# A change to a kernel

A Trainium2 kernel in Tile. Each change is traced through the code before it is run; then its result is given, and at the end why.

## The inputs

From the reference program:

~~~python
D_MODEL = 1024
BATCH = 1
SEQ = 256
DEPTH = 2
N_MIXERS = 2
SSM_EXPAND = 2
D_INNER = SSM_EXPAND * D_MODEL
HEAD_DIM = 64
N_SSM_HEADS = D_INNER // HEAD_DIM
N_GROUPS = 4
HEADS_PER_GROUP = N_SSM_HEADS // N_GROUPS
D_STATE = 128
SSM_CONV = 4
CONV_DIM = D_INNER + 2 * N_GROUPS * D_STATE
IN_PROJ_DIM = 2 * D_INNER + 2 * N_GROUPS * D_STATE + N_SSM_HEADS
CHUNK = 128
CF_KERNEL = 31
N_MEM = 256
XA_HEADS = 4
XA_HEAD_DIM = D_MODEL // XA_HEADS
D_FF = 2816
FFN_CONV = 3
EPS = 1e-6
kernel_name = "hybrid_ssd_conformer_memxattn_convffn"
_first_inputs = setup_inputs
_narrow_inputs = setup_inputs
~~~

The reference program's inputs, by name, type and shape:

~~~text
x: float32 [1, 256, 1024]
mem: float32 [1, 256, 1024]
norm_g: float32 [2, 6, 1024]
ssm_in_w: float32 [1, 1024, 5152]
ssm_conv_w: float32 [1, 4, 3072]
ssm_conv_b: float32 [1, 3072]
ssm_dt_bias: float32 [1, 32]
ssm_A_log: float32 [1, 32]
ssm_D: float32 [1, 32]
ssm_norm_g: float32 [1, 2048]
ssm_out_w: float32 [1, 2048, 1024]
cf_pw1_w: float32 [1, 1024, 2048]
cf_pw1_b: float32 [1, 2048]
cf_dw_w: float32 [1, 31, 1024]
cf_dw_b: float32 [1, 1024]
cf_ln_g: float32 [1, 1024]
cf_ln_b: float32 [1, 1024]
cf_pw2_w: float32 [1, 1024, 1024]
cf_pw2_b: float32 [1, 1024]
xa_mem_g: float32 [2, 1024]
xa_q_w: float32 [2, 1024, 1024]
xa_kv_w: float32 [2, 1024, 2048]
xa_o_w: float32 [2, 1024, 1024]
ffn_in_w: float32 [2, 1024, 5632]
ffn_conv_w: float32 [2, 3, 5632]
ffn_conv_b: float32 [2, 5632]
ffn_out_w: float32 [2, 2816, 1024]
~~~

## The kernel

This version passes the check below.

~~~python
from contextlib import ExitStack
import concourse.bass as bass
import concourse.tile as tile
from concourse import mybir
from concourse.masks import make_identity
from concourse._compat import with_exitstack
F32 = mybir.dt.float32
F32R = mybir.dt.float32r
BF16 = mybir.dt.bfloat16
AF = mybir.ActivationFunctionType
ALU = mybir.AluOpType
AX = mybir.AxisListType
PSUM = bass.MemoryType.PSUM
DRAM = bass.MemoryType.DRAM
P = 128
D = 1024
KT = D // P
T = 256
TT = T // P
DIN = 2048
NH = 32
HD = 64
G = 4
HG = 8
DS = 128
CK = 31
XH = 4
DFF = 2816
FT = DFF // P
EPS = 1e-6
U = 1024
_COLS = [
    ("sconv_w", 4 * 24), ("sconv_b", 24), ("snorm", 16), ("sD", 16),
    ("pw1_b", 16), ("dw_w", 8 * CK), ("dw_b", 8), ("ln_g", 8), ("ln_b", 8),
    ("fconv_w", 2 * 44 * 3), ("fconv_b", 2 * 44),
]
_OFF = {}
_n = 0
for _name, _w in _COLS:
    _OFF[_name] = _n
    _n += _w
NPP = _n
def _plan():
    p = [("B", i) for i in range(G)] + [("C", i) for i in range(G)]
    for i in range(16):
        p += [("xs", i), ("z", i)]
    def run(name, a, b):
        p.extend((name, i) for i in range(a, b))
    run("sout", 0, 16)
    run("k0", 0, 8)
    run("v0", 0, 8)
    run("q0", 0, 8)
    run("o0", 0, 8)
    run("k1", 0, 3)
    run("fi0", 0, 2 * FT)
    run("fo0", 0, FT)
    run("k1", 3, 6)
    run("k1", 6, 8)
    run("v1", 0, 2)
    run("pw1", 0, 16)
    run("v1", 2, 6)
    run("pw2", 0, 8)
    run("v1", 6, 8)
    run("q1", 0, 8)
    run("o1", 0, 8)
    run("fi1", 0, 2 * FT)
    run("fo1", 0, FT)
    return p
PLAN = _plan()
NU = len(PLAN)
NB = 6
NRAW = 4
PLAIN = ("pw1",)
AHEAD = 1
NPOOL = 12
PETAPS = {7: [NPOOL] + list(range(CK - 10, CK))}
NEAR = 6
HOLD = 4
@with_exitstack
def trunk_kernel(ctx: ExitStack, tc: tile.TileContext, x, mem, ws, wdt, pp, hp, gains, memg, pw2b, out):
    nc = tc.nc
    cpool = ctx.enter_context(tc.tile_pool(name="cpool", bufs=1))
    stream = ctx.enter_context(tc.tile_pool(name="stream", bufs=NB))
    big = ctx.enter_context(tc.tile_pool(name="big", bufs=6))
    gpool = ctx.enter_context(tc.tile_pool(name="gpool", bufs=2))
    small = ctx.enter_context(tc.tile_pool(name="small", bufs=4))
    dram = ctx.enter_context(tc.tile_pool(name="dram", bufs=1, space=DRAM))
    ps_mm = ctx.enter_context(tc.tile_pool(name="ps_mm", bufs=4, space=PSUM))
    ps_acc = ctx.enter_context(tc.tile_pool(name="ps_acc", bufs=4, space=PSUM))
    def pmm(name):
        return ps_mm.tile([P, 512], F32, tag="mm", name=name)
    def pacc(name):
        return ps_acc.tile([P, 512], F32, tag="acc", name=name)
    def big_r(name):
        return big.tile([P, 4096], F32R, tag="big", name=name)
    def big_f(name):
        return big.tile([P, 4096], F32, tag="big", name=name)
    xt = [cpool.tile([P, D], F32, tag=f"x{t}", name=f"x{t}") for t in range(TT)]
    nc.sync.dma_start(out=xt[0], in_=x[0:P, :])
    nhalf = cpool.tile([P, 8], F32, tag="nhalf", name="nhalf")
    nc.gpsimd.memset(nhalf, -0.5)
    gq = {}
    def load_gain(key, row, after=None):
        g_t = gpool.tile([P, D], F32, tag="gain", name=f"g_{key}")
        if after is not None:
            nc.gpsimd.tensor_copy(out=g_t[:, 0:1], in_=after)
        nc.sync.dma_start(out=g_t, in_=row.partition_broadcast(P))
        gq[key] = g_t
    load_gain("00", gains[0, 0])
    nc.sync.dma_start(out=xt[1], in_=x[P : 2 * P, :])
    wdt_t = stream.tile([P, U], F32, tag="raw", name="wdt_t", bufs=NRAW)[:, : KT * NH].rearrange("p (k c) -> p k c", k=KT)
    nc.sync.dma_start(out=wdt_t, in_=wdt)
    hp_t = cpool.tile([P, 2 * NH], F32, tag="hp", name="hp_t")
    nc.sync.dma_start(out=hp_t, in_=hp.partition_broadcast(P))
    ppt = cpool.tile([P, NPP], F32, tag="pp", name="ppt")
    nc.sync.dma_start(out=ppt, in_=pp)
    def col(name, i):
        o = _OFF[name] + i
        return ppt[:, o : o + 1]
    ident = cpool.tile([P, P], F32, tag="ident", name="ident")
    make_identity(nc, ident)
    tri = cpool.tile([P, P], F32, tag="tri", name="tri")
    nc.gpsimd.memset(tri, 1.0)
    nc.gpsimd.affine_select(out=tri, in_=tri, pattern=[[1, P]], compare_op=ALU.is_ge, fill=0.0, base=0, channel_multiplier=-1)
    trs = cpool.tile([P, P], F32, tag="trs", name="trs")
    nc.vector.tensor_scalar(out=trs, in0=tri, scalar1=-1.0, scalar2=1.0, op0=ALU.mult, op1=ALU.add)
    ones = cpool.tile([P, P], F32, tag="ones", name="ones")
    nc.vector.memset(ones, 1.0)
    mones = cpool.tile([P, P], F32, tag="mones", name="mones")
    nc.vector.memset(mones, 1.0 / D)
    junk = cpool.tile([P, D], BF16, tag="junk", name="junk")
    raws, halves = {}, {}
    state = {"raw": 0, "split": 0, "use": 0, "first": False, "behind": ()}
    def need_raw(i):
        while state["raw"] <= min(i, NU - 1):
            j = state["raw"]
            r = stream.tile([P, U], F32, tag="raw", name=f"raw{j}", bufs=NRAW)
            nc.sync.dma_start(out=r, in_=ws[j])
            raws[j] = r
            state["raw"] += 1
    def need_split(i):
        while state["split"] <= min(i, NU - 1):
            j = state["split"]
            need_raw(j)
            r = raws.pop(j)
            if PLAN[j][0] in PLAIN:
                halves[j] = (r,)
                state["split"] += 1
                continue
            hi = stream.tile([P, U], F32R, tag="hi", name=f"hi{j}")
            lo = stream.tile([P, U], F32R, tag="lo", name=f"lo{j}")
            with ExitStack() as es:
                for ins in state["behind"]:
                    es.enter_context(tc.issue_after(ins.ins))
                state["behind"] = ()
                if state["first"]:
                    es.enter_context(tc.high_priority())
                split_to(hi, lo, r)
            halves[j] = (hi, lo)
            state["split"] += 1
    kept = {}
    def keep(name, idx):
        kept[name, idx] = take(name, idx)
    def take(name, idx):
        if (name, idx) in kept:
            return kept.pop((name, idx))
        j = state["use"]
        assert PLAN[j] == (name, idx), (PLAN[j], name, idx)
        need_split(j + AHEAD)
        need_raw(j + AHEAD + NRAW)
        state["use"] += 1
        return halves.pop(j)
    def fm_plain(name, idx, act):
        ps = pmm(f"ps_{name}_{idx}")[:, :T]
        w = take(name, idx)[0].rearrange("p (k c) -> p k c", k=KT)
        for k in range(KT):
            nc.tensor.matmul(ps, lhsT=w[:, k], rhs=act[:, k], start=(k == 0), stop=(k == KT - 1))
        tick()
        return ps
    def fm_tile(hl_, act, o):
        hi, lo = (a.rearrange("p (k c) -> p k c", k=KT) for a in hl_)
        ah, al = act
        for k in range(KT):
            nc.tensor.matmul(o, lhsT=hi[:, k], rhs=al[:, k], start=(k == 0), stop=False)
            nc.tensor.matmul(o, lhsT=hi[:, k], rhs=ah[:, k], start=False, stop=False)
            nc.tensor.matmul(o, lhsT=lo[:, k], rhs=ah[:, k], start=False, stop=(k == KT - 1))
    def fm(name, idx, act):
        ps = pmm(f"ps_{name}_{idx}")[:, :T]
        fm_tile(take(name, idx), act, ps)
        tick()
        return ps
    def tm_part(hl_, k, act, accs, t, first, last, hs=(0, 1)):
        hi, lo = hl_
        ah, al = act
        tok = slice(t * P, (t + 1) * P)
        sa, sl = ah(k)[:, tok], al(k)[:, tok]
        for h in hs:
            o = accs[t][h]
            cs = slice(h * 512, (h + 1) * 512)
            nc.tensor.matmul(o, lhsT=sl, rhs=hi[:, cs], start=first, stop=False)
            nc.tensor.matmul(o, lhsT=sa, rhs=lo[:, cs], start=False, stop=False)
            nc.tensor.matmul(o, lhsT=sa, rhs=hi[:, cs], start=False, stop=last)
    def tm(name, n, act, done, hold=HOLD, hooks={}):
        accs = [[pacc(f"a_{name}_{t}_{h}") for h in range(2)] for t in range(TT)]
        for i in range(n - hold):
            if i in hooks:
                hooks[i]()
            u = take(name, i)
            for t in range(TT):
                tm_part(u, i, act, accs, t, i == 0, i == n - 1)
            tick()
        tail = []
        for t in range(TT):
            if t == 0:
                for i in range(n - hold, n):
                    tail.append(take(name, i))
                    tm_part(tail[i - n + hold], i, act, accs, t, i == 0, i == n - 1)
            else:
                for h in range(2):
                    for i in range(n - hold, n):
                        tm_part(tail[i - n + hold], i, act, accs, t, i == 0, i == n - 1, (h,))
                        if i % 2:
                            tick()
            done(t, accs[t])
    clock = {"now": 0, "made": 0}
    pending = []
    def later(n, fn, *args):
        clock["made"] += 1
        pending.append((clock["now"] + n, clock["made"], fn, args))
    def tick():
        clock["now"] += 1
        run_due(clock["now"])
    def run_due(until):
        while True:
            due = sorted(((e[0], e[1], e) for e in pending if e[0] <= until), key=lambda z: z[:2])
            if not due:
                return
            e = due[0][2]
            pending.remove(e)
            e[2](*e[3])
    def rsqrt_col(o, a):
        nc.gpsimd.tensor_tensor(out=o, in0=a, in1=nhalf[:, : a.shape[-1]], op=ALU.pow)
    def split_to(hi, lo, src):
        return (
            nc.scalar.copy(out=hi, in_=src),
            nc.vector.tensor_tensor(out=lo, in0=src, in1=hi, op=ALU.subtract),
        )
    def hl_views(tile_r):
        v = tile_r.rearrange("p (s k c) -> p s k c", s=2, k=KT)
        return v[:, 0], v[:, 1]
    def square_sum(src, name):
        ss = small.tile([P, 2], F32, tag="ss", name=f"ss_{name}")
        for h in range(2):
            nc.scalar.activation(out=junk[:, h * 512 : (h + 1) * 512], in_=src[h], func=AF.Square, scale=1.0 / 32.0, accum_out=ss[:, h : h + 1])
        return ss
    def halves_of(a):
        return [a[:, h * 512 : (h + 1) * 512] for h in range(2)]
    def mean_rsqrt(src, name, tag="rstd", bufs=4):
        ss = square_sum(halves_of(src), name)
        r = small.tile([P, 1], F32, tag=tag, name=f"r_{name}", bufs=bufs)
        nc.vector.tensor_scalar(out=r, in0=ss[:, 0:1], scalar1=ss[:, 1:2], scalar2=EPS, op0=ALU.add, op1=ALU.add)
        rsqrt_col(r, r)
        return r
    def norm(src, gain, name, xn=None):
        r = mean_rsqrt(src, name)
        if xn is None:
            xn = gpool.tile([P, D], F32, tag="xn", name=f"xn_{name}")
        for o, i, g in zip(halves_of(xn), halves_of(src), halves_of(gain)):
            nc.vector.scalar_tensor_tensor(out=o, in0=i, scalar=r, in1=g, op0=ALU.mult, op1=ALU.mult)
        return xn
    def turn(xn, hl_, t, name):
        tok = slice(t * P, (t + 1) * P)
        for h in range(2):
            pt = pmm(f"pt_{name}_{h}")
            for k in range(4):
                nc.tensor.transpose(out=pt[:, k * P : (k + 1) * P], in_=xn[:, h * 512 + k * P : h * 512 + (k + 1) * P], identity=ident)
            ksl = slice(4 * h, 4 * h + 4)
            if not isinstance(hl_, (tuple, list)):
                half = pt.rearrange("p (k c) -> p k c", k=4)
                last = (nc.scalar.copy(out=hl_[:, ksl, tok], in_=half),)
                continue
            last = split_to(hl_[0][:, ksl, tok], hl_[1][:, ksl, tok], pt.rearrange("p (k c) -> p k c", k=4))
        return last
    def post(t, f, gain, name, r1=None, bias=None):
        if bias is not None:
            for o, b in zip(f, halves_of(bias)):
                nc.vector.tensor_tensor(out=o, in0=o, in1=b, op=ALU.add)
        fg = gpool.tile([P, D], F32, tag="xn", name=f"fg_{name}_{t}")
        ss = square_sum(f, f"p{name}_{t}")
        for o, i, g in zip(halves_of(fg), f, halves_of(gain)):
            nc.vector.tensor_tensor(out=o, in0=i, in1=g, op=ALU.mult)
        r = small.tile([P, 1], F32, tag="rstd", name=f"pr_{name}_{t}")
        if r1 is None:
            nc.vector.tensor_scalar(out=r, in0=ss[:, 0:1], scalar1=ss[:, 1:2], scalar2=EPS, op0=ALU.add, op1=ALU.add)
            rsqrt_col(r, r)
        else:
            nc.vector.tensor_scalar(out=r, in0=ss[:, 0:1], scalar1=ss[:, 1:2], scalar2=r1, op0=ALU.add, op1=ALU.mult)
            nc.vector.tensor_scalar(out=r, in0=r, scalar1=r1, scalar2=EPS, op0=ALU.mult, op1=ALU.add)
            rsqrt_col(r, r)
            nc.vector.tensor_tensor(out=r, in0=r, in1=r1, op=ALU.mult)
        for o, xh in zip(halves_of(fg), halves_of(xt[t])):
            nc.vector.scalar_tensor_tensor(out=xh, in0=o, scalar=r, in1=xh, op0=ALU.mult, op1=ALU.add)
        return fg
    class Step:
        def __init__(self, name, gains_, attn=False, **kw):
            self.name, self.gains, self.kw, self.xn, self.attn, self.r = name, gains_, kw, [], attn, []
            self.r1 = kw.pop("r1", None)
        def done(self, t, accs):
            r1 = None if self.r1 is None else self.r1[:, t : t + 1]
            with tc.high_priority():
                xn = post(t, accs, gq[self.gains[0]], self.name, r1=r1, **self.kw)
                if self.attn:
                    for o, i, g in zip(halves_of(xn), halves_of(xt[t]), halves_of(gq[self.gains[1]])):
                        nc.vector.tensor_tensor(out=o, in0=i, in1=g, op=ALU.mult)
                else:
                    norm(xt[t], gq[self.gains[1]], f"{self.name}_{t}", xn)
                self.xn.append(xn)
            if self.attn:
                self.r.append(mean_rsqrt(xt[t], f"{self.name}_{t}", tag="ra", bufs=2))
        def start(self, fills, hl_):
            for f in fills[:1]:
                f()
            with tc.high_priority():
                turn(self.xn[0], hl_, 0, f"{self.name}_0")
            for f in fills[1:]:
                f()
            with tc.high_priority():
                state["behind"] = turn(self.xn[1], hl_, 1, f"{self.name}_1")
    hs = hl_views(big_r("hT_s"))
    xns = [norm(xt[t], gq["00"], f"s_{t}") for t in range(TT)]
    for t in range(TT):
        turn(xns[t], hs, t, f"s_{t}")
    def cut(tile_, *widths):
        o, got = 0, []
        for w in widths:
            got.append(tile_[:, o : o + w])
            o += w
        assert o <= 4096, o
        return got
    BT, CT, Btok, dtv, csn, dta, wend, tmpa, tmpb, tmpc, cv2, *sl1 = cut(
        big_f("sc1"), G * T, G * T, G * P, 64, 64, 64, 32, 64, 64, 64, T, *[P] * 6)
    BT, CT, Btok = (a.rearrange("p (g c) -> p g c", g=G) for a in (BT, CT, Btok))
    mt0, *xs_slots = cut(big_f("sc2"), 2560, *[T] * 6)
    mt1, *sl3 = cut(big_f("sc3"), 2560, *[T] * 6)
    mt_slots = [mt0, mt1]
    xd_slots = xs_slots[4:6] + sl3[0:1]
    sz_slots, cv_slots = sl3[1:4], sl3[4:6] + [cv2]
    xw_slots, prev_slots = sl1[0:3], sl1[3:6]
    dtr, csr = xs_slots[3][:NH], xs_slots[2][:64, :P]
    dth = stream.tile([P, U], F32R, tag="hi", name="dth").rearrange("p (k c) -> p k c", k=KT)
    dtl = stream.tile([P, U], F32R, tag="lo", name="dtl").rearrange("p (k c) -> p k c", k=KT)
    nc.vector.memset(dth.bitcast(F32), 0.0)
    nc.vector.memset(dtl.bitcast(F32), 0.0)
    split_to(dth[:, :, :NH], dtl[:, :, :NH], wdt_t)
    pdt = pmm("pdt")[:, :T]
    fm_tile((dth.rearrange("p k c -> p (k c)"), dtl.rearrange("p k c -> p (k c)")), hs, pdt)
    nc.scalar.copy(out=dtr, in_=pdt[:NH])
    aneg = hp_t[:, NH : 2 * NH]
    nc.scalar.activation(out=aneg, in_=aneg, func=AF.Exp)
    cs_d = dram.tile([64, P], F32, tag="cs_d", name="cs_d")
    def dt_turn():
        ptd = pmm("ptd")
        for c in range(2):
            nc.tensor.transpose(out=ptd[:, c * NH : (c + 1) * NH], in_=dtr[:, c * P : (c + 1) * P], identity=ident[:NH, :NH])
        two = lambda a: a.rearrange("p (c h) -> p c h", c=2)
        bias2 = hp_t[:, 0:NH].unsqueeze(1).broadcast_to([P, 2, NH])
        v = dtv
        nc.vector.tensor_tensor(out=two(v), in0=two(ptd[:, : 2 * NH]), in1=bias2, op=ALU.add)
        nc.vector.scalar_tensor_tensor(out=tmpa, in0=v, scalar=-1.0, in1=v, op0=ALU.mult, op1=ALU.min)
        nc.scalar.activation(out=tmpa, in_=tmpa, func=AF.Exp)
        nc.vector.tensor_scalar(out=tmpb, in0=tmpa, scalar1=2.0, scalar2=None, op0=ALU.add)
        nc.vector.reciprocal(out=tmpb, in_=tmpb)
        nc.vector.tensor_tensor(out=tmpa, in0=tmpa, in1=tmpb, op=ALU.mult)
        nc.vector.tensor_tensor(out=tmpb, in0=tmpa, in1=tmpa, op=ALU.mult)
        nc.vector.tensor_scalar(out=tmpc, in0=tmpb, scalar1=2.0 / 17.0, scalar2=None, op0=ALU.mult)
        for n in (15, 13, 11, 9, 7, 5, 3):
            nc.vector.scalar_tensor_tensor(out=tmpc, in0=tmpc, scalar=2.0 / n, in1=tmpb, op0=ALU.add, op1=ALU.mult)
        nc.vector.scalar_tensor_tensor(out=tmpc, in0=tmpc, scalar=2.0, in1=tmpa, op0=ALU.add, op1=ALU.mult)
        nc.vector.scalar_tensor_tensor(out=dtv, in0=v, scalar=0.0, in1=tmpc, op0=ALU.max, op1=ALU.add)
        nc.vector.scalar_tensor_tensor(out=two(dta), in0=two(dtv), scalar=-1.0, in1=aneg.unsqueeze(1).broadcast_to([P, 2, NH]), op0=ALU.mult, op1=ALU.mult)
    def dt_sums():
        pcs = pmm("pcs")
        nc.tensor.matmul(pcs[:64, 128:256], lhsT=dta, rhs=tri, start=True, stop=True)
        nc.tensor.matmul(pcs[:, 0:64], lhsT=tri, rhs=dta, start=True, stop=True)
        nc.tensor.matmul(pcs[:, 64:96], lhsT=trs, rhs=dta[:, 0:NH], start=True, stop=True)
        nc.vector.tensor_copy(out=csr, in_=pcs[:64, 128:256])
        nc.sync.dma_start(out=cs_d, in_=csr)
        nc.vector.tensor_copy(out=csn, in_=pcs[:, 0:64])
        nc.scalar.activation(out=wend, in_=pcs[:, 64:96], func=AF.Exp)
        nc.vector.tensor_tensor(out=wend, in0=wend, in1=dtv[:, 0:NH], op=ALU.mult)
    later(1, dt_turn)
    later(6, dt_sums)
    later(7, lambda: prep_load(0))
    later(9, lambda: prep(0))
    conv_n = [0]
    def conv4(ps, ct, out_ap):
        acc = cv_slots[conv_n[0] % 3]
        conv_n[0] += 1
        nc.scalar.activation(out=acc, in_=ps, func=AF.Identity, scale=col("sconv_w", 4 * ct + 3), bias=col("sconv_b", ct))
        for s in (1, 2, 3):
            nc.vector.scalar_tensor_tensor(out=acc[:, s:], in0=ps[:, : T - s], scalar=col("sconv_w", 4 * ct + 3 - s), in1=acc[:, s:], op0=ALU.mult, op1=ALU.add)
        nc.scalar.activation(out=out_ap, in_=acc, func=AF.Silu)
    grp = {}
    def prep_load(g):
        slot = mt_slots[g % 2]
        mts = []
        for c in range(2):
            mt = slot[:, c * 1024 : (c + 1) * 1024]
            nc.sync.dma_start(out=mt, in_=cs_d[c * NH + g * HG : c * NH + (g + 1) * HG, :].rearrange("h i -> (h i)").partition_broadcast(P))
            mts.append(mt.rearrange("p (h i) -> p h i", h=HG))
        E3 = slot[:, 2048:].rearrange("p (q i) -> p q i", q=4)
        src = cs_d[NH + g * HG : NH + (g + 1) * HG, :].rearrange("(q two) i -> two q i", two=2)
        for half in range(2):
            nc.sync.dma_start(out=E3[half * 64 : (half + 1) * 64], in_=src[half].partition_broadcast(64))
        grp[g] = (mts, E3)
    def prep(g):
        mts, E3 = grp[g]
        slot = mt_slots[g % 2]
        for c in range(2):
            for h in range(HG):
                j = c * NH + g * HG + h
                nc.vector.tensor_scalar(out=mts[c][:, h], in0=mts[c][:, h], scalar1=csn[:, j : j + 1], scalar2=0.0, op0=ALU.subtract, op1=ALU.min)
        nc.scalar.activation(out=slot, in_=slot, func=AF.Exp)
        pcb = pmm(f"pcb{g}")
        for c in range(2):
            cc = slice(c * P, (c + 1) * P)
            nc.tensor.matmul(pcb[:, cc], lhsT=BT[:, g, cc], rhs=CT[:, g, cc], start=True, stop=True)
        nc.tensor.transpose(out=pcb[:, T : T + P], in_=BT[:, g, :P], identity=ident)
        nc.scalar.copy(out=Btok[:, g], in_=pcb[:, T : T + P])
        cbm = small.tile([P, 2, P], F32, tag="w1", name=f"cbm{g}")
        nc.vector.tensor_tensor(out=cbm, in0=pcb[:, :T].rearrange("p (c i) -> p c i", c=2), in1=tri.unsqueeze(1).broadcast_to([P, 2, P]), op=ALU.mult)
        for c in range(2):
            nc.vector.tensor_tensor(out=mts[c], in0=mts[c], in1=cbm[:, c].unsqueeze(1).broadcast_to([P, HG, P]), op=ALU.mult)
    yg = [hl_views(big_r("yg0")), hl_views(big_r("yg1"))]
    def yh(k):
        return yg[k // 8][0][:, k % 8]
    def yl(k):
        return yg[k // 8][1][:, k % 8]
    sums = {}
    tiles = {}
    def x_turn(ft):
        xs, xd, xw = xs_slots[ft % 4], xd_slots[ft % 3], xw_slots[ft % 3]
        pt = (pmm if ft == 15 else pacc)(f"ptx{ft}")
        for c in range(2):
            nc.tensor.transpose(out=pt[:, c * P : (c + 1) * P], in_=xs[:, c * P : (c + 1) * P], identity=ident)
        he = lambda a: a.rearrange("p (h e) -> p h e", h=2)
        for c in range(2):
            h0 = c * NH + 2 * ft
            cc = slice(c * P, (c + 1) * P)
            nc.vector.tensor_tensor(out=he(xd[:, cc]), in0=he(pt[:, cc]), in1=dtv[:, h0 : h0 + 2].unsqueeze(2).broadcast_to([P, 2, HD]), op=ALU.mult)
        for h in range(2):
            hc_ = slice(h * HD, (h + 1) * HD)
            nc.scalar.activation(out=xw[:, hc_], in_=pt[:, hc_], func=AF.Copy, scale=wend[:, 2 * ft + h : 2 * ft + h + 1])
        tiles[ft] = pt
    def y_diag(ft):
        g, q = ft // 4, ft % 4
        xd, pt = xd_slots[ft % 3], tiles[ft]
        mts = grp[g][0]
        nc.tensor.matmul(pt[:, T : T + P], lhsT=Btok[:, g], rhs=xw_slots[ft % 3], start=True, stop=True)
        py = (pmm if ft >= 14 else pacc)(f"py{ft}")
        for hf in range(2):
            for c in range(2):
                nc.tensor.matmul(
                    py[hf * HD : (hf + 1) * HD, c * P : (c + 1) * P], lhsT=xd[:, c * P + hf * HD : c * P + (hf + 1) * HD],
                    rhs=mts[c][:, 2 * q + hf], start=True, stop=True)
        nc.scalar.copy(out=prev_slots[ft % 3], in_=pt[:, T : T + P])
        tiles[ft] = py
    def y_off(ft):
        g, q = ft // 4, ft % 4
        py, E3 = tiles.pop(ft), grp[g][1]
        nc.tensor.matmul(py[:, T : T + P], lhsT=prev_slots[ft % 3], rhs=CT[:, g, P:], start=True, stop=True)
        yt = small.tile([P, T], F32, tag="w1", name=f"yt{ft}")
        y2 = small.tile([P, P], F32, tag="w1", name=f"y2{ft}")
        nc.vector.scalar_tensor_tensor(out=yt, in0=xs_slots[ft % 4], scalar=col("sD", ft), in1=py[:, :T], op0=ALU.mult, op1=ALU.add)
        nc.vector.tensor_tensor(out=y2, in0=py[:, T : T + P], in1=E3[:, q], op=ALU.mult)
        nc.vector.tensor_tensor(out=yt[:, P:], in0=yt[:, P:], in1=y2, op=ALU.add)
        nc.vector.tensor_tensor(out=yt, in0=yt, in1=sz_slots[ft % 3], op=ALU.mult)
        sq = small.tile([P, T], F32, tag="w1" if ft else "mean", name=f"sq{ft}", bufs=None if ft else 1)
        nc.scalar.activation(out=sq, in_=yt, func=AF.Square)
        nc.scalar.activation(out=yh(ft), in_=yt, func=AF.Copy, scale=col("snorm", ft))
        nc.vector.scalar_tensor_tensor(out=yl(ft), in0=yt, scalar=col("snorm", ft), in1=yh(ft), op0=ALU.mult, op1=ALU.subtract)
        if ft == 0:
            sums["sq"] = sq
        else:
            nc.gpsimd.tensor_tensor(out=sums["sq"], in0=sums["sq"], in1=sq, op=ALU.add)
    for nm, dst, c0 in (("B", BT, 16), ("C", CT, 20)):
        for i in range(G):
            conv4(fm(nm, i, hs), c0 + i, dst[:, i])
    for ft in range(16):
        if ft % 4 == 0 and ft < 12:
            later(4, prep_load, ft // 4 + 1)
            later(6, prep, ft // 4 + 1)
        conv4(fm("xs", ft, hs), ft, xs_slots[ft % 4])
        later(1, x_turn, ft)
        later(3, y_diag, ft)
        later(4, y_off, ft)
        nc.scalar.activation(out=sz_slots[ft % 3], in_=fm("z", ft, hs), func=AF.Silu)
    load_gain("01", gains[0, 1], after=csn[:, 0:1])
    load_gain("02", gains[0, 2], after=csn[:, 0:1])
    r1 = small.tile([P, TT], F32, tag="r1", name="r1", bufs=1)
    def r1_done():
        psq = pmm("psq")
        for t in range(TT):
            nc.tensor.matmul(psq[:, t : t + 1], lhsT=sums["sq"][:, t * P : (t + 1) * P], rhs=ones[:, 0:1], start=True, stop=True)
        nc.vector.tensor_scalar(out=r1, in0=psq[:, :TT], scalar1=1.0 / DIN, scalar2=EPS, op0=ALU.mult, op1=ALU.add)
        rsqrt_col(r1, r1)
    later(6, r1_done)
    def load_mem(l, mv, after):
        gm = gpool.tile([P, D], F32, tag="mem", name=f"gm{l}", bufs=1)
        nc.gpsimd.tensor_copy(out=gm[:, 0:1], in_=after)
        nc.sync.dma_start(out=gm, in_=memg[l].partition_broadcast(P))
        for t in range(TT):
            m = gpool.tile([P, D], F32, tag="xn", name=f"mem{l}_{t}")
            nc.gpsimd.tensor_copy(out=m[:, 0:1], in_=after)
            nc.sync.dma_start(out=m, in_=mem[t * P : (t + 1) * P, :])
            later(2 + 2 * t, lambda t_, m_: later(2, turn, norm(m_, gm, f"m{l}_{t_}", m_), mv, t_, f"m{l}_{t_}"), t, m)
    def k_unit(l, i, mv, kv):
        split_to(kv[0][:, i], kv[1][:, i], fm(f"k{l}", i, mv))
    def v_views(l):
        v4 = big_r(f"v{l}").rearrange("p (s t c) -> p s t c", s=2, t=TT)
        return v4[:, 0], v4[:, 1]
    def v_chunk(l, i, mv, vv, between=None):
        ps = pmm(f"ps_v{l}_{i}")
        us = [[a.rearrange("p (k c) -> p k c", k=4) for a in take(f"v{l}", 2 * i + c)] for c in range(2)]
        for t in range(TT):
            tok = slice(t * P, (t + 1) * P)
            o = ps[:, t * T : (t + 1) * T]
            for k in range(KT):
                hi, lo = (a[:, k % 4] for a in us[k // 4])
                nc.tensor.matmul(o, lhsT=mv[1][:, k, tok], rhs=hi, start=(k == 0), stop=False)
                nc.tensor.matmul(o, lhsT=mv[0][:, k, tok], rhs=lo, start=False, stop=False)
                nc.tensor.matmul(o, lhsT=mv[0][:, k, tok], rhs=hi, start=False, stop=(k == KT - 1))
            tick()
            if t == 0 and between is not None:
                between()
        cs = slice(i * T, (i + 1) * T)
        split_to(vv[0][:, :, cs], vv[1][:, :, cs], ps.rearrange("p (t c) -> p t c", t=TT))
    mv0 = hl_views(big_r("memT0"))
    later(7, load_mem, 0, mv0, r1[:, 0:1])
    st_s = Step("s", ("01", "02"), attn=True, r1=r1)
    tm("sout", 16, (yh, yl), st_s.done)
    def attention(l, ha, rs, kv, vv, done, mid=None):
        qT = hl_views(big_r(f"qT{l}"))
        pvs = {}
        st = small.tile([P, XH, TT, 2], F32, tag="st", name=f"st{l}", bufs=1)
        rq = small.tile([P, 2, TT], F32, tag="rq", name=f"rq{l}", bufs=1)
        for t in range(TT):
            for s, f in ((0, 1.0 / 16.0), (1, -1.0 / 16.0)):
                nc.vector.tensor_scalar(out=rq[:, s, t : t + 1], in0=rs[t], scalar1=f, scalar2=None, op0=ALU.mult)
        late = {}
        def scores(h):
            ps = pmm(f"psc{l}_{h}")
            pv = pvs[h] = small.tile([P, TT, T], F32, tag="w2", name=f"pv{l}_{h}", bufs=3)
            for t in range(TT):
                o = ps[:, t * T : (t + 1) * T]
                tok = slice(t * P, (t + 1) * P)
                for k in range(2):
                    d = 2 * h + k
                    nc.tensor.matmul(o, lhsT=qT[1][:, d, tok], rhs=kv[0][:, d], start=(k == 0), stop=False)
                    nc.tensor.matmul(o, lhsT=qT[0][:, d, tok], rhs=kv[1][:, d], start=False, stop=False)
                    nc.tensor.matmul(o, lhsT=qT[0][:, d, tok], rhs=kv[0][:, d], start=False, stop=(k == 1))
            mx = st[:, h, :, 0]
            nc.vector.tensor_reduce(out=mx, in_=ps.rearrange("p (t c) -> p t c", t=TT), axis=AX.X, op=ALU.max)
            nc.vector.tensor_tensor(out=mx, in0=mx, in1=rq[:, 1], op=ALU.mult)
            for t in range(TT):
                nc.scalar.activation(out=pv[:, t], in_=ps[:, t * T : (t + 1) * T], func=AF.Exp, scale=rq[:, 0, t : t + 1], bias=st[:, h, t, 0:1], accum_out=st[:, h, t, 1:2])
            nc.vector.reciprocal(out=st[:, h, :, 1], in_=st[:, h, :, 1])
            for t in range(TT):
                nc.vector.tensor_scalar(out=pv[:, t], in0=pv[:, t], scalar1=st[:, h, t, 1:2], scalar2=None, op0=ALU.mult)
        def p_turn(h):
            if h == 0:
                late["p"] = big_r(f"ptr{l}").rearrange("p (h s m c) -> p h s m c", h=XH, s=2, m=2)
            ptv = late["p"]
            pt = pmm(f"ptp{l}_{h}")
            for m in range(2):
                for t in range(TT):
                    nc.tensor.transpose(out=pt[:, m * T + t * P : m * T + (t + 1) * P], in_=pvs[h][:, t, m * P : (m + 1) * P], identity=ident)
            split_to(ptv[:, h, 0], ptv[:, h, 1], pt.rearrange("p (m c) -> p m c", m=2))
        def values(h):
            if h == 0:
                late["o"] = hl_views(big_r(f"oT{l}"))
            oT, ptv = late["o"], late["p"]
            po = pmm(f"po{l}_{h}")
            for c in range(2):
                o = po[:, c * T : (c + 1) * T]
                cs = slice(h * T + c * P, h * T + (c + 1) * P)
                for m in range(2):
                    nc.tensor.matmul(o, lhsT=vv[0][:, m, cs], rhs=ptv[:, h, 1, m], start=(m == 0), stop=False)
                    nc.tensor.matmul(o, lhsT=vv[1][:, m, cs], rhs=ptv[:, h, 0, m], start=False, stop=False)
                    nc.tensor.matmul(o, lhsT=vv[0][:, m, cs], rhs=ptv[:, h, 0, m], start=False, stop=(m == 1))
            sl = slice(2 * h, 2 * h + 2)
            split_to(oT[0][:, sl], oT[1][:, sl], po.rearrange("p (k c) -> p k c", k=2))
        for i in range(KT):
            ps = fm(f"q{l}", i, ha)
            split_to(qT[0][:, i], qT[1][:, i], ps)
            if i % 2:
                later(1, scores, i // 2)
                later(3, p_turn, i // 2)
                later(4, values, i // 2)
        run_due(clock["now"])
        if mid is not None:
            mid()
        tm(f"o{l}", KT, (lambda k: late["o"][0][:, k], lambda k: late["o"][1][:, k]), done)
    def ffn(l, hf, done):
        hid = [hl_views(big_r(f"hid{l}_{i}")) for i in range(3)]
        for i in range(FT):
            acc = small.tile([P, 2, T], F32, tag="w2", name=f"facc{l}_{i}", bufs=3)
            for c in range(2):
                ct = l * 44 + c * FT + i
                u = fm(f"fi{l}", 2 * i + c, hf)
                nc.scalar.activation(out=acc[:, c], in_=u, func=AF.Identity, scale=col("fconv_w", 3 * ct + 2), bias=col("fconv_b", ct))
                for s in (1, 2):
                    nc.vector.scalar_tensor_tensor(out=acc[:, c, s:], in0=u[:, : T - s], scalar=col("fconv_w", 3 * ct + 2 - s), in1=acc[:, c, s:], op0=ALU.mult, op1=ALU.add)
            nc.scalar.activation(out=acc[:, 0], in_=acc[:, 0], func=AF.Silu)
            nc.vector.tensor_tensor(out=acc[:, 1], in0=acc[:, 0], in1=acc[:, 1], op=ALU.mult)
            split_to(hid[i // 8][0][:, i % 8], hid[i // 8][1][:, i % 8], acc[:, 1])
        tm(f"fo{l}", FT, (lambda k: hid[k // 8][0][:, k % 8], lambda k: hid[k // 8][1][:, k % 8]), done)
    ha0 = hl_views(big_r("hT_a0"))
    kv0 = hl_views(big_r("k0"))
    vv0 = v_views(0)
    st_s.start([lambda: [k_unit(0, i, mv0, kv0) for i in range(2)], lambda: [k_unit(0, i, mv0, kv0) for i in range(2, 8)], lambda: [v_chunk(0, i, mv0, vv0) for i in range(4)]], ha0)
    def gains_for(*keys):
        for k in keys:
            load_gain(k, gains[int(k[0]), int(k[1])])
    later(3, gains_for, "03", "04")
    st_a0 = Step("a0", ("03", "04"))
    mv1 = []
    def mem1():
        mv1.extend(hl_views(big_r("memT1")))
        load_mem(1, mv1, gq["04"][:, 0:1])
    attention(0, ha0, st_s.r, kv0, vv0, st_a0.done, mid=mem1)
    hf0 = hl_views(big_r("hT_f0"))
    kv1 = hl_views(big_r("k1"))
    st_a0.start([lambda: k_unit(1, 0, mv1, kv1), lambda: [k_unit(1, i, mv1, kv1) for i in (1, 2)]], hf0)
    st_f0 = Step("f0", ("05", "10"))
    later(4, gains_for, "05", "10")
    ffn(0, hf0, st_f0.done)
    hc_ = big_f("hT_c")
    hc = hc_[:, : KT * T].rearrange("p (k c) -> p k c", k=KT)
    qones = hc_[:, KT * T : KT * T + P]
    nc.gpsimd.memset(qones, 2.0 / D)
    st_f0.start([lambda: k_unit(1, 3, mv1, kv1), lambda: [k_unit(1, i, mv1, kv1) for i in (4, 5)]], hc)
    cc_ = big_f("cc")
    cin = cc_[:, : 8 * T].rearrange("p (k c) -> p k c", k=8)
    cout = cc_[:, 8 * T :].rearrange("p (k c) -> p k c", k=8)
    pbuf = big_f("pbuf").rearrange("p (k c) -> p k c", c=T)
    made = {"p": 0}
    def tap(i, s):
        return col("dw_w", i * CK + CK - 1 - s)
    def conv(i):
        acc = pacc(f"cacc{i}").rearrange("p (c t) -> p c t", c=2)
        on_pe = PETAPS.get(i, ())
        for n, s in enumerate(on_pe):
            nc.tensor.matmul(acc[:, 0, s:], lhsT=diag[i, s], rhs=cin[:, i, : T - s], start=(n == 0), stop=(n == len(on_pe) - 1))
        with tc.high_priority():
            for c in range(2):
                s = NPOOL + c
                if s not in on_pe:
                    nc.scalar.activation(out=acc[:, c, s:], in_=cin[:, i, : T - s], func=AF.Copy, scale=tap(i, s))
        for s in range(NPOOL + 2, CK):
            if s in on_pe:
                continue
            o = acc[:, (s - NPOOL) % 2, s:]
            nc.vector.scalar_tensor_tensor(out=o, in0=cin[:, i, : T - s], scalar=tap(i, s), in1=o, op0=ALU.mult, op1=ALU.add)
        sums = [cout[:, i]]
        nc.scalar.activation(out=cout[:, i], in_=cin[:, i], func=AF.Identity, scale=tap(i, 0), bias=col("dw_b", i))
        for s in range(1, NPOOL):
            q = pbuf[:, made["p"] % 16]
            made["p"] += 1
            nc.scalar.activation(out=q[:, s:], in_=cin[:, i, : T - s], func=AF.Copy, scale=tap(i, s))
            if s == 1:
                sums.append(q)
            else:
                o = sums[s % 2][:, s:]
                nc.gpsimd.tensor_tensor(out=o, in0=o, in1=q[:, s:], op=ALU.add)
        nc.gpsimd.tensor_tensor(out=cout[:, i, 1:], in0=cout[:, i, 1:], in1=sums[1][:, 1:], op=ALU.add)
        return i, acc
    def conv_sum(i, acc):
        for c in range(2):
            o = cout[:, i, NPOOL + c :]
            nc.vector.tensor_tensor(out=o, in0=o, in1=acc[:, c, NPOOL + c :], op=ALU.add)
    for k in (("k1", 6), ("k1", 7), ("v1", 0), ("v1", 1)):
        keep(*k)
    later(6, gains_for, "11", "12")
    diag = {}
    for i, taps in PETAPS.items():
        for s in taps:
            diag[i, s] = hc_[:, KT * T + (1 + len(diag)) * P :][:, :P]
            nc.scalar.activation(out=diag[i, s], in_=ident, func=AF.Copy, scale=tap(i, s))
    assert len(diag) < 16
    state["first"] = True
    parts = []
    for i in range(8):
        pa = fm_plain("pw1", 2 * i, hc)
        pg = fm_plain("pw1", 2 * i + 1, hc)
        sg = small.tile([P, T], F32, tag="w1", name=f"sg{i}")
        with tc.high_priority():
            nc.scalar.activation(out=sg, in_=pg, func=AF.Sigmoid, bias=col("pw1_b", 8 + i))
            nc.vector.scalar_tensor_tensor(out=cin[:, i], in0=pa, scalar=col("pw1_b", i), in1=sg, op0=ALU.add, op1=ALU.mult)
        parts.append(conv(i))
        if i:
            conv_sum(*parts[i - 1])
        if i == NEAR:
            near = pacc("near")[:, :T]
            for j in range(4):
                nc.tensor.matmul(near, lhsT=qones, rhs=cout[:, j], start=(j == 0), stop=(j == 3))
    conv_sum(*parts[7])
    def centre(tiles):
        for i in tiles:
            nc.vector.tensor_tensor(out=cout[:, i], in0=cout[:, i], in1=near, op=ALU.subtract)
    centre(range(8))
    vv1 = v_views(1)
    k_unit(1, 6, mv1, kv1)
    k_unit(1, 7, mv1, kv1)
    pmean = pacc("pmean")[:, :T]
    pgram = [pacc(f"pgram{t}")[:, :P] for t in range(TT)]
    def sums(tiles):
        for i in tiles:
            nc.tensor.matmul(pmean, lhsT=mones, rhs=cout[:, i], start=(i == 0), stop=(i == 7))
            for t in range(TT):
                ct = cout[:, i, t * P : (t + 1) * P]
                nc.tensor.matmul(pgram[t], lhsT=ct, rhs=ct, start=(i == 0), stop=(i == 7))
    sums(range(5))
    v_chunk(1, 0, mv1, vv1)
    sums(range(5, 8))
    nc.scalar.activation(out=junk[:, 0:1], in_=cout[:, 7, 0:1], func=AF.Silu)
    lr = small.tile([P, 2, TT], F32, tag="lr", name="lr", bufs=1)
    for t in range(TT):
        for c, (src, f) in enumerate(((pgram[t], 1.0 / D), (pmean[:, t * P : (t + 1) * P], 1.0))):
            dj = small.tile([P, P], F32, tag="w1", name=f"dj{t}{c}")
            nc.vector.scalar_tensor_tensor(out=dj, in0=src, scalar=f, in1=ident, op0=ALU.mult, op1=ALU.mult, accum_out=lr[:, c, t : t + 1])
    rs = small.tile([P, TT], F32, tag="lrs", name="rs", bufs=1)
    nc.vector.tensor_tensor(out=rs, in0=lr[:, 1], in1=lr[:, 1], op=ALU.mult)
    nc.vector.scalar_tensor_tensor(out=rs, in0=lr[:, 0], scalar=EPS, in1=rs, op0=ALU.add, op1=ALU.subtract)
    rsqrt_col(rs, rs)
    for i in range(8):
        nc.vector.tensor_tensor(out=cout[:, i], in0=cout[:, i], in1=pmean, op=ALU.subtract)
    prb = pacc("prb")
    def spread():
        for t in range(TT):
            nc.tensor.matmul(prb[:, t * P : (t + 1) * P], lhsT=rs[:, t : t + 1].broadcast_to([P, P]), rhs=ident, start=True, stop=True)
    state["first"] = False
    v_chunk(1, 1, mv1, vv1, spread)
    v_chunk(1, 2, mv1, vv1)
    yc = hl_views(big_r("yc"))
    for i in range(8):
        nc.vector.tensor_tensor(out=cout[:, i], in0=cout[:, i], in1=prb[:, :T], op=ALU.mult)
        nc.scalar.activation(out=cout[:, i], in_=cout[:, i], func=AF.Silu, scale=col("ln_g", i), bias=col("ln_b", i))
        split_to(yc[0][:, i], yc[1][:, i], cout[:, i])
    b2 = gpool.tile([P, D], F32, tag="mem", name="b2", bufs=1)
    nc.sync.dma_start(out=b2, in_=pw2b.partition_broadcast(P))
    st_c = Step("c", ("11", "12"), attn=True, bias=b2)
    tm("pw2", KT, (lambda k: yc[0][:, k], lambda k: yc[1][:, k]), st_c.done)
    ha1 = hl_views(big_r("hT_a1"))
    st_c.start([lambda: None, lambda: v_chunk(1, 3, mv1, vv1)], ha1)
    later(3, gains_for, "13", "14")
    st_a1 = Step("a1", ("13", "14"))
    attention(1, ha1, st_c.r, kv1, vv1, st_a1.done)
    hf1 = hl_views(big_r("hT_f1"))
    st_a1.start([], hf1)
    later(4, gains_for, "15")
    def done_f1(t, accs):
        post(t, accs, gq["15"], "f1")
        nc.sync.dma_start(out=out[t * P : (t + 1) * P, :], in_=xt[t])
    ffn(1, hf1, done_f1)
    assert not pending, pending
def _layout(i):
    import numpy as np
    A = {k: np.asarray(v) for k, v in i.items()}
    win = A["ssm_in_w"][0]
    XB, BB, CB, DT = DIN, 2 * DIN, 2 * DIN + G * DS, 2 * DIN + 2 * G * DS
    fm_src = {
        "z": win[:, :DIN], "xs": win[:, XB:BB], "B": win[:, BB:CB], "C": win[:, CB:DT],
        "k0": A["xa_kv_w"][0][:, :D], "k1": A["xa_kv_w"][1][:, :D],
        "v0": A["xa_kv_w"][0][:, D:], "v1": A["xa_kv_w"][1][:, D:],
        "q0": A["xa_q_w"][0], "q1": A["xa_q_w"][1],
    }
    pair_src = {"pw1": A["cf_pw1_w"][0], "fi0": A["ffn_in_w"][0], "fi1": A["ffn_in_w"][1]}
    tm_src = {
        "sout": A["ssm_out_w"][0], "o0": A["xa_o_w"][0], "o1": A["xa_o_w"][1], "pw2": A["cf_pw2_w"][0],
        "fo0": A["ffn_out_w"][0], "fo1": A["ffn_out_w"][1],
    }
    ws = np.empty((NU, P, U), np.float32)
    for j, (name, n) in enumerate(PLAN):
        if name[0] == "v":
            c = fm_src[name].reshape(2, 4, P, -1)[n % 2, :, :, n // 2 * 256 : (n // 2 + 1) * 256]
            ws[j] = c.transpose(1, 0, 2).reshape(P, U)
        elif name in fm_src:
            c = fm_src[name].reshape(KT, P, -1)[..., n * P : (n + 1) * P]
            ws[j] = c.transpose(1, 0, 2).reshape(P, U)
        elif name in pair_src:
            c = pair_src[name].reshape(KT, P, 2, -1)[:, :, n % 2, n // 2 * P : (n // 2 + 1) * P]
            ws[j] = c.transpose(1, 0, 2).reshape(P, U)
        else:
            ws[j] = tm_src[name].reshape(-1, P, D)[n]
    wdt = np.ascontiguousarray(win[:, DT:].reshape(KT, P, NH).transpose(1, 0, 2))
    def ch(a):
        a = a.reshape(a.shape[:-1] + (-1, P))
        return np.moveaxis(a, -1, 0)
    pp = np.empty((P, NPP), np.float32)
    def put(name, a):
        w = dict(_COLS)[name]
        pp[:, _OFF[name] : _OFF[name] + w] = a.reshape(P, w)
    put("sconv_w", ch(A["ssm_conv_w"][0]).transpose(0, 2, 1))
    put("sconv_b", ch(A["ssm_conv_b"][0]))
    put("snorm", ch(A["ssm_norm_g"][0]))
    put("sD", ch(np.repeat(A["ssm_D"][0], HD)))
    put("pw1_b", ch(A["cf_pw1_b"][0]))
    put("dw_w", ch(A["cf_dw_w"][0]).transpose(0, 2, 1))
    put("dw_b", ch(A["cf_dw_b"][0]))
    put("ln_g", ch(A["cf_ln_g"][0]))
    put("ln_b", ch(A["cf_ln_b"][0]))
    put("fconv_w", ch(A["ffn_conv_w"]).transpose(0, 1, 3, 2))
    put("fconv_b", ch(A["ffn_conv_b"]))
    hp = np.concatenate([A["ssm_dt_bias"][0], A["ssm_A_log"][0]])
    return {
        "x": A["x"][0], "mem": A["mem"][0], "ws": ws, "wdt": wdt, "pp": pp, "hp": hp,
        "gains": A["norm_g"], "memg": A["xa_mem_g"], "pw2b": A["cf_pw2_b"][0],
    }
_INS = ["x", "mem", "ws", "wdt", "pp", "hp", "gains", "memg", "pw2b"]
_OUTS = [((T, D), "float32")]
def kernel(**inputs):
    import numpy as _np
    import concourse.bacc as _bacc
    import concourse.tile as _tile
    from concourse import mybir as _mybir
    from concourse.bass_utils import run_bass_kernel_spmd as _run
    laid = _layout(inputs)
    nc = _bacc.Bacc("TRN2", target_bir_lowering=False, num_devices=1)
    arrays, args = {}, []
    for name in _INS:
        a = _np.ascontiguousarray(laid[name])
        arrays[f"in_{name}_dram"] = a
        args.append(nc.dram_tensor(f"in_{name}_dram", a.shape, _mybir.dt.from_np(a.dtype), kind="ExternalInput").ap())
    for i, (shape, dtype) in enumerate(_OUTS):
        dt = _mybir.dt.from_np(_np.dtype(dtype))
        args.append(nc.dram_tensor(f"out_{i}_dram", shape, dt, kind="ExternalOutput").ap())
    with _tile.TileContext(nc) as tc:
        trunk_kernel(tc, *args)
    r = _run(nc, [arrays], core_ids=[0])
    got = tuple(r.results[0][f"out_{i}_dram"] for i in range(len(_OUTS)))
    return got[0].reshape(1, T, D)
~~~

## The check

Each version is built for the chip and then run in the instruction-level simulator with its race detector on. The run must end, and the outputs must be finite and agree with the reference within bounds. A version can fail by a data race, a semaphore race, a deadlock, NaN or inf, wrong values, a read of memory that it has not written, or a refusal by the build. The simulator fills memory that was never written with NaN and refuses most reads of bytes that still belong to an earlier tile. Tile gives a tile its slot at its first write; tiles of one tag take their slots in the order in which the code first writes them, while other ready work may be reordered; a deadlock over slots is found when the kernel is built.

## Change 1, to the kernel above

~~~diff
--- before.py
+++ after.py
@@ -97,8 +97,10 @@
         return big.tile([P, 4096], F32, tag="big", name=name)
     xt = [cpool.tile([P, D], F32, tag=f"x{t}", name=f"x{t}") for t in range(TT)]
     nc.sync.dma_start(out=xt[0], in_=x[0:P, :])
-    nhalf = cpool.tile([P, 8], F32, tag="nhalf", name="nhalf")
+    consts = cpool.tile([P, 8], F32, tag="consts", name="consts")
+    nhalf, ones = consts[:, 0:7], consts[:, 7:8]
     nc.gpsimd.memset(nhalf, -0.5)
+    nc.gpsimd.memset(ones, 1.0)
     gq = {}
     def load_gain(key, row, after=None):
         g_t = gpool.tile([P, D], F32, tag="gain", name=f"g_{key}")
@@ -124,8 +126,6 @@
     nc.gpsimd.affine_select(out=tri, in_=tri, pattern=[[1, P]], compare_op=ALU.is_ge, fill=0.0, base=0, channel_multiplier=-1)
     trs = cpool.tile([P, P], F32, tag="trs", name="trs")
     nc.vector.tensor_scalar(out=trs, in0=tri, scalar1=-1.0, scalar2=1.0, op0=ALU.mult, op1=ALU.add)
-    ones = cpool.tile([P, P], F32, tag="ones", name="ones")
-    nc.vector.memset(ones, 1.0)
     mones = cpool.tile([P, P], F32, tag="mones", name="mones")
     nc.vector.memset(mones, 1.0 / D)
     junk = cpool.tile([P, D], BF16, tag="junk", name="junk")
@@ -268,12 +268,27 @@
         for o, i, g in zip(halves_of(xn), halves_of(src), halves_of(gain)):
             nc.vector.scalar_tensor_tensor(out=o, in0=i, scalar=r, in1=g, op0=ALU.mult, op1=ALU.mult)
         return xn
+    def scaled(xn, src, gain, name):
+        with tc.high_priority():
+            for o, i, g in zip(halves_of(xn), halves_of(src), halves_of(gain)):
+                nc.vector.tensor_tensor(out=o, in0=i, in1=g, op=ALU.mult)
+            r = mean_rsqrt(src, name)
+            dr = small.tile([P, P], F32, tag="dr", name=f"dr_{name}", bufs=2)
+            nc.vector.tensor_scalar(out=dr, in0=ident, scalar1=r, scalar2=None, op0=ALU.mult)
+        return xn, dr
     def turn(xn, hl_, t, name):
+        dr = None
+        if isinstance(xn, tuple):
+            xn, dr = xn
         tok = slice(t * P, (t + 1) * P)
         for h in range(2):
             pt = pmm(f"pt_{name}_{h}")
             for k in range(4):
-                nc.tensor.transpose(out=pt[:, k * P : (k + 1) * P], in_=xn[:, h * 512 + k * P : h * 512 + (k + 1) * P], identity=ident)
+                o, i = pt[:, k * P : (k + 1) * P], xn[:, h * 512 + k * P : h * 512 + (k + 1) * P]
+                if dr is None:
+                    nc.tensor.transpose(out=o, in_=i, identity=ident)
+                else:
+                    nc.tensor.matmul(o, lhsT=i, rhs=dr, start=True, stop=True)
             ksl = slice(4 * h, 4 * h + 4)
             if not isinstance(hl_, (tuple, list)):
                 half = pt.rearrange("p (k c) -> p k c", k=4)
@@ -313,7 +328,7 @@
                     for o, i, g in zip(halves_of(xn), halves_of(xt[t]), halves_of(gq[self.gains[1]])):
                         nc.vector.tensor_tensor(out=o, in0=i, in1=g, op=ALU.mult)
                 else:
-                    norm(xt[t], gq[self.gains[1]], f"{self.name}_{t}", xn)
+                    xn = scaled(xn, xt[t], gq[self.gains[1]], f"{self.name}_{t}")
                 self.xn.append(xn)
             if self.attn:
                 self.r.append(mean_rsqrt(xt[t], f"{self.name}_{t}", tag="ra", bufs=2))
@@ -501,7 +516,7 @@
     def r1_done():
         psq = pmm("psq")
         for t in range(TT):
-            nc.tensor.matmul(psq[:, t : t + 1], lhsT=sums["sq"][:, t * P : (t + 1) * P], rhs=ones[:, 0:1], start=True, stop=True)
+            nc.tensor.matmul(psq[:, t : t + 1], lhsT=sums["sq"][:, t * P : (t + 1) * P], rhs=ones, start=True, stop=True)
         nc.vector.tensor_scalar(out=r1, in0=psq[:, :TT], scalar1=1.0 / DIN, scalar2=EPS, op0=ALU.mult, op1=ALU.add)
         rsqrt_col(r1, r1)
     later(6, r1_done)
@@ -724,12 +739,12 @@
     v_chunk(1, 0, mv1, vv1)
     sums(range(5, 8))
     nc.scalar.activation(out=junk[:, 0:1], in_=cout[:, 7, 0:1], func=AF.Silu)
-    lr = small.tile([P, 2, TT], F32, tag="lr", name="lr", bufs=1)
+    lr = small.tile([P, 3, TT], F32, tag="lr", name="lr", bufs=1)
     for t in range(TT):
         for c, (src, f) in enumerate(((pgram[t], 1.0 / D), (pmean[:, t * P : (t + 1) * P], 1.0))):
             dj = small.tile([P, P], F32, tag="w1", name=f"dj{t}{c}")
             nc.vector.scalar_tensor_tensor(out=dj, in0=src, scalar=f, in1=ident, op0=ALU.mult, op1=ALU.mult, accum_out=lr[:, c, t : t + 1])
-    rs = small.tile([P, TT], F32, tag="lrs", name="rs", bufs=1)
+    rs = lr[:, 2]
     nc.vector.tensor_tensor(out=rs, in0=lr[:, 1], in1=lr[:, 1], op=ALU.mult)
     nc.vector.scalar_tensor_tensor(out=rs, in0=lr[:, 0], scalar=EPS, in1=rs, op0=ALU.add, op1=ALU.subtract)
     rsqrt_col(rs, rs)
~~~

### Trace

1. Hunks in order.
   - Constants: `nhalf` (8 columns) becomes `consts[:, 0:7]`, and `ones` becomes `consts[:, 7:8]`. GpSimd fills both.
   - The old 128-column `ones` tile and its vector memset go.
   - `scaled` is added, with tag "dr" in pool `small`, [128,128] F32, `bufs=2`. `turn` accepts a tuple and then uses matmuls in place of transposes, in the same "mm" banks.
   - `Step.done` calls `scaled` where it called `norm` for non-attention steps.
   - `r1_done` takes `rhs=ones`.
   - `lr` grows to [P,3,2], `rs` becomes `lr[:, 2]`, and tag "lrs" disappears.

2. Constants: does any reader want more columns than remain? `rsqrt_col` takes `nhalf[:, : a.shape[-1]]`. The widths are 1 (`r` in `mean_rsqrt` and `post`) and 2 (`r1`, `rs`), and 2 ≤ 7. The printed readers of `ones` reduce to the one in `r1_done`; `mones` and `qones` are separate buffers. The former read was `ones[:, 0:1]`, of shape [128,1], and the new `ones` has that shape. Both ranges are written at the top: columns 0..6 by `nc.gpsimd.memset(nhalf, -0.5)` and column 7 by the next memset. No column is left unwritten. The cross-engine read by TensorE is a tracked dependency on the tile.

3. Space: does the new tag fit? Bytes per partition before the change, with small tiles rounded to 32 B:
   - `cpool`: x 8192, nhalf 32, hp 256, pp 792×4 = 3168, five [P,P] tiles 2560, junk 2048. Sum 16256.
   - `stream`: raw 4×4096 = 16384, hi 24576, lo 24576. Sum 65536.
   - `big`: 6×16384 = 98304.
   - `gpool`: gain 8192, xn 8192, mem 4096. Sum 20480.
   - `small`: w1 4×1024 = 4096, mean 1024, w2 3×2048 = 6144, ss 128, rstd 128, ra 64, r1 32, st 64, rq 32, lr 32, lrs 32. Sum 11776.
   - Total 212352.

   The Trainium skill's SBUF page gives about 208 KiB usable, which is 212992, so 640 B are free by this count. The change adds 2×512 = 1024 for dr, removes 512 for `ones` and 32 for lrs, and `lr` stays within 32 (24 B). The net is +480, for a total of 212832, leaving 160 B. It fits by this sum. The "about" in the limit and any reserve outside the printed lines leave a residue of risk.

4. Arithmetic of `scaled` and `turn`: is the result the same transposed norm? `dr` is `ident` times the per-partition `r`, so dr[p,q] = r[p] when p = q and 0 otherwise. `matmul(o, lhsT=i, rhs=dr)` computes i.T @ dr. With `i` of shape [128 tokens, 128 features], o[f,q] = xn[q,f]·r[q]. `xn` holds src·gain, so o is the normalised value transposed, as before. The order of the two multiplications differs by a rounding. Both operands are F32, and the output is a [128,128] F32 slice of a 512-column bank.

5. PSUM in that matmul: does one `start=True` harm its three neighbours in the bank? For k = 0 the columns are 0..127, k = 1 has 128..255, and k = 3 has 384..511. The PSUM page states that a first matmul clears bits over the bank but leaves data; each group here is one matmul, so nothing later accumulates and the cleared bits are harmless. The split or copy reads `pt` after all four, by tracked dependencies.

6. Are all tuple consumers prepared? `self.xn.append(xn)` holds (xn, dr) for a0, f0 and a1. The readers are `turn(self.xn[0], ...)` and `turn(self.xn[1], ...)` in `start`, and `turn` unpacks under `isinstance(xn, tuple)`. For f0 the target `hc` is a single view and the copy branch is taken, after the same matmuls. Steps s and c have `attn=True` and append a tile. The calls from `load_mem` and the initial turns pass tiles from `norm`, so `dr` is None and the transpose remains.

7. Order inside `scaled`: `post` returns `fg`, whose last readers are the two `scalar_tensor_tensor` updates into `xt[t]`. `scaled` overwrites `fg` half by half with xt·gain, a write-after-read on one tile that Tile tracks. `square_sum` then reads the updated `xt[t]`, also tracked. Vector produces `r`'s sum, GpSimd raises it to the power, and Vector reads `r` for `dr`; each is a tracked dependency on `r`, including the return from GpSimd. Nested `tc.high_priority()` only affects ordering preference.

8. Slots of "dr": can two buffers deadlock? Writes go a0_0, a0_1, f0_0, f0_1, a1_0, a1_1. f0_0 takes a0_0's slot, whose last reader is the second-half matmul of a0's t=0 turn. That turn needs a0's xn and mm banks and precedes the whole of ffn 0, whose output f0_0 depends on. No cycle arises. a1_0 likewise waits on f0_0's turn, which produced `hc` long before. Tag "xn" keeps its former order and lifetime, and tag "rstd" has 4 buffers, with `r` released once `dr` is written.

9. Between t=0 and t=1: does done(1) need something held until `start`? With two dr slots, a0_0 and a0_1 coexist, and the two xn slots coexist as before. In step a0, the memory tiles of `load_mem(1, ...)` use tag "xn" and first write during attention through `later`; their order against `fg_a0_0` is set by the unchanged calls.

10. `rs = lr[:, 2]`: is shape or aliasing a problem? `lr[:, 2]` is [128,2] at floats 4..5; `lr[:, 0]` is 0..1 and `lr[:, 1]` is 2..3. The `accum_out` writes for c = 0,1 fill floats 0..3 before the Vector product writes floats 4..5. The next op reads `lr[:, 0]` and `rs` and writes `rs` elementwise in place. `rsqrt_col(rs, rs)` has width 2. `spread` slices `rs[:, t : t + 1]` and broadcasts it to [P,P], the same access on a view. `lr` lives until `spread`'s matmuls; with `bufs=1` and one allocation nothing contends.

11. Weighing. No fault was found. The riskiest new access is the diag matmul in `turn`, closed by `scalar1=r` on `ident` plus `lhsT=i`. The remaining exposure is SBUF: 480 B more against about 640 free, offset by the removed `ones` and "lrs". A refusal for space would come first if an unseen reserve exceeded 160 B. The forecast is a pass.

Verdict before the run: it passes the check (chance of passing: 87 in 100).

### Result

The version passed the check.

## Why change 1 passed

A near version was refused by the build:

~~~text
ValueError: Not enough space for pool "small" with 12.5 kb per partition, max_allocated=0 in MemoryType.SB. There was 11.96875 kb per partition left
  Pool allocated at kernel.py:86
  line 854, in kernel: trunk_kernel(tc, *args)
~~~

From that version to this one:

~~~diff
--- before.py
+++ after.py
@@ -98,6 +98,8 @@
     xt = [cpool.tile([P, D], F32, tag=f"x{t}", name=f"x{t}") for t in range(TT)]
     nc.sync.dma_start(out=xt[0], in_=x[0:P, :])
-    nhalf = cpool.tile([P, 8], F32, tag="nhalf", name="nhalf")
+    consts = cpool.tile([P, 8], F32, tag="consts", name="consts")
+    nhalf, ones = consts[:, 0:7], consts[:, 7:8]
     nc.gpsimd.memset(nhalf, -0.5)
+    nc.gpsimd.memset(ones, 1.0)
     gq = {}
     def load_gain(key, row, after=None):
@@ -125,6 +127,4 @@
     trs = cpool.tile([P, P], F32, tag="trs", name="trs")
     nc.vector.tensor_scalar(out=trs, in0=tri, scalar1=-1.0, scalar2=1.0, op0=ALU.mult, op1=ALU.add)
-    ones = cpool.tile([P, P], F32, tag="ones", name="ones")
-    nc.vector.memset(ones, 1.0)
     mones = cpool.tile([P, P], F32, tag="mones", name="mones")
     nc.vector.memset(mones, 1.0 / D)
@@ -517,5 +517,5 @@
         psq = pmm("psq")
         for t in range(TT):
-            nc.tensor.matmul(psq[:, t : t + 1], lhsT=sums["sq"][:, t * P : (t + 1) * P], rhs=ones[:, 0:1], start=True, stop=True)
+            nc.tensor.matmul(psq[:, t : t + 1], lhsT=sums["sq"][:, t * P : (t + 1) * P], rhs=ones, start=True, stop=True)
         nc.vector.tensor_scalar(out=r1, in0=psq[:, :TT], scalar1=1.0 / DIN, scalar2=EPS, op0=ALU.mult, op1=ALU.add)
         rsqrt_col(r1, r1)
@@ -740,10 +740,10 @@
     sums(range(5, 8))
     nc.scalar.activation(out=junk[:, 0:1], in_=cout[:, 7, 0:1], func=AF.Silu)
-    lr = small.tile([P, 2, TT], F32, tag="lr", name="lr", bufs=1)
+    lr = small.tile([P, 3, TT], F32, tag="lr", name="lr", bufs=1)
     for t in range(TT):
         for c, (src, f) in enumerate(((pgram[t], 1.0 / D), (pmean[:, t * P : (t + 1) * P], 1.0))):
             dj = small.tile([P, P], F32, tag="w1", name=f"dj{t}{c}")
             nc.vector.scalar_tensor_tensor(out=dj, in0=src, scalar=f, in1=ident, op0=ALU.mult, op1=ALU.mult, accum_out=lr[:, c, t : t + 1])
-    rs = small.tile([P, TT], F32, tag="lrs", name="rs", bufs=1)
+    rs = lr[:, 2]
     nc.vector.tensor_tensor(out=rs, in0=lr[:, 1], in1=lr[:, 1], op=ALU.mult)
     nc.vector.scalar_tensor_tensor(out=rs, in0=lr[:, 0], scalar=EPS, in1=rs, op0=ALU.add, op1=ALU.subtract)
~~~

The tight place is SBUF space. Tag "dr" adds 2 × 512 = 1024 B to pool `small`: 11776 + 1024 = 12800 B, which is the 12.5 kb of the near version's message. The message leaves 11.96875 kb = 12256 B, so that version was 544 B short.

The lines that differ recover exactly that. Packing `nhalf, ones = consts[:, 0:7], consts[:, 7:8]` and dropping the 128-column `ones` tile returns 512 B to the space left, since `consts` keeps the 32 B of the old `nhalf` tile. `rs = lr[:, 2]` drops tag "lrs", 32 B, while `lr` grows from 16 to 24 B and stays in its padded 32. Now 12768 B are wanted and 12256 + 512 = 12768 B are left, a margin of 0 B on the message's figures.

The deciding rule is the builder's: a pool must fit in what the earlier pools left. The number comes from the message; the tile sizes come from the code. The SBUF page's approximate 208 KiB would give 12416 B for the near version, 160 B more than the message; what takes those bytes is not shown.

The views keep every use valid: `rsqrt_col` needs at most 2 columns of `nhalf`, `r1_done` needs one of `ones`, and `lr[:, 2]` overlaps neither accumulated pair.

On a chip. No chip run of this version is shown, and a pass in the simulator leaves that open.

The trace in hindsight. Step 3 decided it, with the right pool sum of 11776 B and net growth of 480 B, but the wrong limit. "640 B are free": the message gives 12256 − 11776 = 480. "leaving 160 B": the margin is 0.

Step 9, "first write during attention through `later`", is false: `load_mem` writes those tiles at once with `nc.gpsimd.tensor_copy(out=m[:, 0:1], in_=after)`; only the norm and turn are deferred.

Step 11 repeats "about 640 free" (480) and says 480 is "offset by the removed `ones` and "lrs"", though 480 is already net of both.

The doubt about a reserve outside the printed lines is settled by the message: 160 B are missing from the page's figure, and the version fits exactly. The rest of the steps hold, and the pass agrees with them in the simulator.

To carry over. When a change adds a tag to a nearly full SBUF, add up padded bytes times buffers for every pool, and treat the SBUF page's approximate usable size as uncertain by at least the 160 B seen here before calling a small margin safe.
